# A change to a kernel

A Trainium2 kernel in raw Bass. Each change is traced through the code before it is run; then its result is given, and at the end why.

## The inputs

From the reference program:

~~~python
D_MODEL = 2048
BATCH = 1
SEQ = 256
DEPTH = 1
MEM_LEN = 256
ROPE_THETA = 500000.0
EPS = 1e-6
Q_BLOCK = 128
NEG = -1e30
NSA_HEADS = 16
NSA_KV_HEADS = 4
NSA_HPG = NSA_HEADS // NSA_KV_HEADS
NSA_DK = 96
NSA_DV = 64
NSA_ROT = NSA_DK // 4
CMP_BLOCK = 32
CMP_STRIDE = 16
SEL_BLOCK = 64
SEL_TOPK = 16
WINDOW = 512
MLA_HEADS = 16
MLA_NOPE = 64
MLA_ROPE = 32
MLA_DV = 64
MLA_Q_RANK = 512
MLA_KV_RANK = 256
XA_HEADS = 4
XA_DIM = 128
D_FF = 4 * D_MODEL
SPLITS = (NSA_HEADS * NSA_DK,
          NSA_KV_HEADS * NSA_DK, NSA_KV_HEADS * NSA_DV,
          NSA_KV_HEADS * NSA_DK, NSA_KV_HEADS * NSA_DV,
          NSA_KV_HEADS * NSA_DK, NSA_KV_HEADS * NSA_DV,
          NSA_HEADS * 3,
          MLA_Q_RANK, MLA_KV_RANK, MLA_ROPE,
          D_MODEL, D_MODEL)
D_IN = (NSA_HEADS * NSA_DK + 3 * NSA_KV_HEADS * (NSA_DK + NSA_DV) + NSA_HEADS * 3
        + MLA_Q_RANK + MLA_KV_RANK + MLA_ROPE + 2 * D_MODEL)
PLE_DIM = 256
HEAD_DIM = 128
ATTN_HEADS = 8
def setup_inputs(seed=0):
    out = dict(first_inputs(seed))
    for name, value in second_inputs(seed + 1).items():
        if name != "x":
            out[name + "_2"] = value
    return out
def setup_inputs(seed=0):
    import zlib
    import numpy as np
    out = dict(_drawn_inputs(seed))
    spreads = {}
    factors = {'g_mix': 7.244,
     'cmp_pos_k': 8.0,
     'cmp_pos_v': 8.0,
     'mla_g_q': 8.0,
     'mla_g_kv': 8.0,
     'g_xattn': 8.0,
     'g_mem': 8.0,
     'g_mlp': 2.667,
     'q_norm_2': 8.0,
     'k_norm_2': 8.0,
     'g_ret_2': 3.051,
     'g_ple_2': 22.522,
     'b_ple_gate_2': 200.0}
    for name, (base, spread) in spreads.items():
        noise = np.random.default_rng([zlib.crc32(name.encode()), seed]).standard_normal(out[name].shape)
        drawn = base * np.exp(spread * noise) if base else spread * noise
        out[name] = __import__('jax').numpy.asarray(drawn.astype(out[name].dtype))
    for name, factor in factors.items():
        out[name] = (out[name] * factor).astype(out[name].dtype)
    return out
~~~

## The kernel

This version passes the check below. Parts that the changes do not touch are left out, as marked.

~~~python
from contextlib import ExitStack
import numpy as np
import concourse.bass as bass
from concourse import mybir
F32 = mybir.dt.float32
F32R = mybir.dt.float32r
BF16 = mybir.dt.bfloat16
ALU = mybir.AluOpType
ACT = mybir.ActivationFunctionType
AX = mybir.AxisListType
ds = bass.ds
P = 128
SEQ = 256
TT = SEQ // P
D = 2048
KT = D // P
COLS = 512
GKT = 4
GSIZE = GKT * COLS
RAW = 4
SPLIT = 2
EPS = 1e-6
NEG = -1e30
HEADS, KVH, DK, DV = 16, 4, 96, 64
HPG = HEADS // KVH
# ... lines 26 to 32 left out
O_GN = O_VW + KVH * DV
O_CQ = O_GN + 3 * HEADS
QR, KVR, ROPE = 512, 256, 32
O_CKV = O_CQ + QR
O_KR = O_CKV + KVR
QKV = O_KR + ROPE
O_GA, O_GB = QKV, QKV + D
ROTA = DK // 4
NOPE = 64
CB, CS = 32, 16
NC = (SEQ - CB) // CS + 1
# ... lines 44 to 88 left out
    for name, (at, n) in CONST.items():
        one[:, at:at + n] = np.asarray(parts[name], f32).reshape(P, n)
    two = np.zeros((P, NCONST2), f32)
# ... lines 92 to 94 left out
    for tq, tk in ((0, 0), (1, 0), (1, 1)):
# ... lines 96 to 101 left out
    for name, (at, n) in CONST2.items():
# ... lines 103 to 108 left out
    def val(self, name, off=0, div=1, mul=1):
        v = (self.n[name] + off) // div * mul
        if self.i is None:
            return v
        assert self.step[name] % div == 0
        return self.i * (self.step[name] // div * mul) + v
# ... lines 115 to 131 left out
def plan_items():
    items = []
    def add(kind, **what):
        n = sum(x["kind"] == kind for x in items)
        p = sum(x["kind"] in ("attn", "ret") for x in items)
        u = sum(x["kind"] in ("attn", "ret", "cmp") for x in items)
        items.append(dict(kind=kind, n=n, p=p, u=u, **what))
        return n
# ... lines 140 to 143 left out
        kind, g = groups[i]
        return [("q", kind, g, i % 2), ("k", kind, g, i % 2)]
    for what, kind, g, slot in preps(0):
        last = add("prep", what=what, fam=kind, g=g, slot=slot)
    for i, (kind, g) in enumerate(groups):
        nxt, need = preps(i + 1), last + 1
        if nxt:
# ... lines 151 to 161 stand in the diff
                last = add("prep", what=what, fam=k2, g=g2, slot=s2)
    first = len(items)
    for what in "kq":
        last = add("prep", what=what, fam="xa", g=0, slot=0)
    for pair in (0, 1):
# ... lines 167 to 169 left out
    for what, kind, g, slot in preps(0):
        last = add("prep", what=what, fam=kind, g=g, slot=slot)
    for i, (kind, g) in enumerate(groups):
        nxt, need = preps(i + 1), last + 1
        if i == 0:
            what, k2, g2, s2 = nxt.pop(0)
            last = add("prep", what=what, fam=k2, g=g2, slot=s2)
        for pair in (0, 1):
            add("ret" if kind == "ret" else "attn", fam=kind, g=g, slot=i % 2, pair=pair, br=0, need=need)
            if nxt:
                what, k2, g2, s2 = nxt.pop(0)
                last = add("prep", what=what, fam=k2, g=g2, slot=s2)
    return items, (range(0, first), range(first, second), range(second, len(items)))
# ... lines 183 to 188 stand in the diff
    total = 471
    ctx = ExitStack()
    with ctx:
        base = -(-nc.sbuf_base // 64) * 64
        KB = 1024
# ... lines 194 to 199 left out
        A_AT, B_AT, H_AT, W_AT = 64 * KB, 96 * KB, 128 * KB, 144 * KB
# ... lines 201 to 205 left out
        qkv = sb("qkv", [P, TT, QKV], F32, W_AT)
# ... lines 207 to 211 left out
        chi = sb("chi", [P, 6, SEQ], F32R, H_AT)
        clo = sb("clo", [P, 6, SEQ], F32R, H_AT + 6 * KB)
        qT = sb("qT", [P, 2, 4 * SEQ], F32, H_AT)
        kT = sb("kT", [P, 2, 4 * SEQ], F32, H_AT + 8 * KB)
        kcat = sb("kcat", [P, TT, HEADS, DK], F32, B_AT)
        vm = sb("vm", [P, TT, HEADS * DV], F32, B_AT + 12 * KB)
# ... lines 218 to 256 left out
        pr = sb("pr", [P, TT, D], F32, W_AT + 16 * KB)
# ... lines 258 to 267 left out
        identb = sc("identb", [P], BF16)
        maskb = sc("maskb", [P], BF16)
        gT = sc("gT", [P])
        gT2 = sc("gT2", [14])
# ... lines 272 to 274 left out
        rstd = sc("rstd", [11, TT])
        gsig = sc("gsig", [TT, HEADS, 3])
        kccT = sc("kccT", [NB4], parts=DK)
# ... lines 278 to 280 left out
        csum = sc("csum", [4, 8])
# ... lines 282 to 284 left out
        pc_s = nc.alloc_sbuf_tensor_at("pc_s", [P, TT, HPG, NC], F32, offset=base + B_AT + 21 * KB)
        pc = nc.alloc_sbuf_tensor_at("pc", [P, TT, HPG, 32], F32, offset=base + B_AT + 22 * KB)
# ... lines 287 to 293 left out
        def const(name):
            at, n = CONST[name]
            return con[:, at:at + n]
# ... lines 297 to 300 left out
        acc = [ctx.enter_context(nc.psum_tensor(f"acc{s}", [P, 2 * COLS], F32)) for s in range(2)]
        tb = [ctx.enter_context(nc.psum_tensor(f"tb{s}", [P, 2 * COLS], F32)) for s in range(2)]
        def sem(name):
            return ctx.enter_context(nc.semaphore(name))
# ... lines 305 to 313 left out
        raw_in = [sem(f"raw_in{s}") for s in range(RAW)]
        w_hi, w_lo, mm_done = sem("w_hi"), sem("w_lo"), sem("mm_done")
        acc_free = [sem(f"acc_free{s}") for s in range(2)]
        turn_ready, turn_hi, turned = sem("turn_ready"), sem("turn_hi"), sem("turned")
        small_ready = sem("small_ready")
        ssq_done, var_ready, rstd_ready = sem("ssq_done"), sem("var_ready"), sem("rstd_ready")
        h_ready = sem("h_ready")
        hid_ready = sem("hid_ready")
        a_link, v_link = sem("a_link"), sem("v_link")
        cmp_t, cmp_pos, cmp_h, cmp_in, cmp_th, cmp_g, cmp_o, cmp_end = map(sem, (
            "cmp_t", "cmp_pos", "cmp_h", "cmp_in", "cmp_th", "cmp_g", "cmp_o", "cmp_end"))
        mla_ready, gsig_ready = sem("mla_ready"), sem("gsig_ready")
        front, prep_done, exp_done = sem("front"), sem("prep_done"), sem("exp_done")
        cmp_mask, cmp_sub, cmp_exp = sem("cmp_mask"), sem("cmp_sub"), sem("cmp_exp")
        cmp_p, cmp_pt, cmp_pts, cmp_pv, cmp_done = map(sem, (
            "cmp_p", "cmp_pt", "cmp_pts", "cmp_pv", "cmp_done"))
        max_done, pt_done, pv_done, o_done = map(sem, ("max_done", "pt_done", "pv_done", "o_done"))
        pts_done, ptv_done = sem("pts_done"), sem("ptv_done")
        qk_var, qk_rstd, qk_ready, r_var, r_rstd, r_ready = map(sem, (
# ... lines 333 to 338 stand in the diff
        tok = lambda ap: ap.rearrange("(t p) n -> p t n", p=P)
        block = ctx.enter_context(nc.Block())
# ... lines 341 to 357 left out
        G_FILL, FILL_KT, FILL_COLS = 45, 8, 256
        FILL_UNITS = 2 * KT
# ... lines 360 to 376 stand in the diff
            at, seen = {}, 0
            for m in sorted(FILL):
                for _ in range(FILL[m]):
                    seen += 1
                    if seen % FILL_KT == 0:
# ... lines 382 to 387 stand in the diff
        R_Z = 10
        NSSQ = {R_X: 4, R_CQ: 1, R_CKV: 1, R_MEM: 4}
# ... lines 390 to 393 left out
        def col(n):
            return slice(n * COLS, (n + 1) * COLS)
# ... lines 396 to 398 left out
        def v2(ap):
            return ap.rearrange("p (t n) -> p t n", t=2)
        @block.sync
        def _(sp):
# ... lines 403 to 528 left out
        def _(pe):
            w = Walk()
            def turn(srcs, wait=None, into=None):
                if wait:
                    wait()
                if w.n["turn"] >= 2:
                    pe.wait_ge(turned, w.val("turn", -1))
                for n, src in enumerate(srcs):
                    last = nc.tensor.transpose((into or tb[w.n["turn"] % 2])[:, n * P:(n + 1) * P], src, ident)
                last.then_inc(turn_ready, 1)
                w.n["turn"] += 1
            def pieces(src, c0, n=GKT):
                return [src[:, t, c0 + k * P:c0 + (k + 1) * P] for k in range(n) for t in range(TT)]
            def products(c, n0, cols, hi, lo, kts, slot, goff, gcols, first, last):
                for k, kt in enumerate(kts):
                    for t in range(TT):
                        o = acc[c % 2][:, t * COLS:t * COLS + cols]
                        tt = slice(t * P, (t + 1) * P)
                        wc = slice(k * gcols + goff, k * gcols + goff + cols)
                        st, sp_ = first and k == 0, last and k == len(kts) - 1
                        nc.tensor.matmul(o, hi[:, kt, tt], whi[:, slot, wc], start=st, stop=False)
                        nc.tensor.matmul(o, hi[:, kt, tt], wlo[:, slot, wc], start=False, stop=False)
                        mm = nc.tensor.matmul(o, lo[:, kt, tt], whi[:, slot, wc], start=False, stop=sp_)
                return mm
# ... lines 553 to 556 left out
            def chunk(hi, lo, kts=KT, kt0=0, cols=COLS, hook=None, need=()):
# ... lines 558 to 561 left out
                for j in range(groups):
                    if j in hooks:
                        hooks[j]()
                    if j in need:
                        pe.wait_ge(turned, w.val("turn", -need[j] if isinstance(need, dict) else 0))
                    pe.wait_ge(w_lo, w.val("group", 1))
                    products(w.n["chunk"], 0, cols, hi, lo, [kt0 + j * gk + k for k in range(gk)],
                             w.n["group"] % SPLIT, 0, cols, j == 0, j == groups - 1).then_inc(mm_done, 1)
                    w.n["group"] += 1
                w.n["chunk"] += 1
            AHEAD = {0: 2, 1: 1, 2: 1, 3: 0}
            def two_chunks(hi, lo, kt0, need=True):
                if need:
                    pe.wait_ge(turned, w.val("turn"))
# ... lines 576 to 585 stand in the diff
            def busy(n):
                for _ in range(n):
                    nc.tensor.matmul(tb[1][:, COLS:2 * COLS], junk[:, 0:P], junk[:, :], start=True, stop=True)
# ... lines 589 to 592 left out
            nc.tensor.transpose(tb[1][:, 0:KT], grows[0:KT, :], ident[0:KT, 0:KT]).then_inc(setup, 1)
# ... lines 594 to 708 left out
            def fill(n):
                for u in range(filled[0], filled[0] + n):
# ... lines 711 to 727 left out
                    if k == FILL_KT - 1:
                        last.then_inc(mm_done, 1)
                        w.n["group"] += 1
                filled[0] += n
            def attend(call, ready):
                ms = list(calls[call])
                pe.wait_ge(turned, w.val("turn"))
                c = w.n["chunk"]
                def front_of(m):
# ... lines 737 to 742 left out
                    if it["kind"] == "prep":
                        key = (it["fam"], it["what"])
                        if key in ready:
                            pe.wait_ge(*ready.pop(key))
                        d = DHEAD[it["fam"]]
# ... lines 748 to 763 stand in the diff
                        d = DHEAD[f]
# ... lines 765 to 773 stand in the diff
                                last = nc.tensor.matmul(o[:, SEQ:CAUSAL], k[:, P:SEQ], q[:, P:SEQ],
                                                        start=True, stop=True)
                            elif f == "xa":
                                for t in range(TT):
                                    last = nc.tensor.matmul(o[:, t * SEQ:(t + 1) * SEQ], q[:, t * P:(t + 1) * P],
# ... lines 779 to 788 stand in the diff
                    it = items[m]
                    if it["kind"] == "attn":
# ... lines 791 to 795 left out
                        pr_ = bufs(it["fam"])[2]
# ... lines 797 to 801 left out
                    elif it["kind"] == "cmp":
                        pe.wait_ge(cmp_p, it["n"] + 1)
# ... lines 804 to 807 left out
                def end_of(m):
# ... lines 809 to 822 left out
                    else:
# ... lines 824 to 829 left out
                        for n in range(2):
                            hd = 4 * it["g"] + 2 * it["pair"] + n
                            for t in range(TT):
                                bs = [b for b, (tq, _) in enumerate(BLOCKS[f]) if tq == t]
# ... lines 834 to 839 left out
                for m in range(ms[0], ms[-1] + 3):
                    if m <= ms[-1]:
# ... lines 842 to 856 stand in the diff
                        taken_by(pe, c)
                    if extra:
# ... lines 859 to 964 left out
        NORMS = (R_X, R_CQ, R_CKV, R_MEM, R_XA, R_MLP, R_FIN, R_MIX2, R_FFN2, R_PLE)
# ... lines 966 to 968 left out
        def _(act):
            w = Walk()
            def conv(n):
                for _ in range(n):
                    g = w.n["group"]
                    if w.i is None and g >= total:
                        return
                    act.wait_ge(raw_in[g % RAW], w.val("group", 0, RAW, 16) + 16)
                    if g >= SPLIT:
                        act.wait_ge(mm_done, w.val("group", 1 - SPLIT))
                    n_ = elements(g) if w.i is None else GSIZE
                    nc.scalar.activation(whi[:, g % SPLIT, 0:n_], raw[:, g % RAW, 0:n_], ACT.Copy).then_inc(w_hi, 1)
                    w.n["group"] += 1
            def block_of(n, hook=None, ev=None, early=False):
                def out():
                    act.wait_ge(mm_done, w.val("used", n))
                    ev()
                hooks = hook if isinstance(hook, dict) else {n // 2: hook} if hook else {}
                for j in range(n + 1):
                    if j in hooks:
                        hooks[j]()
                    if early and j == n - 1:
                        out()
                    if j < n:
                        conv(1)
                if ev and not early:
                    out()
                w.n["used"] += n
                w.n["chunk"] += 1
            def take(dst, func=ACT.Copy, r=None, cols=COLS, src=lambda s: s, by=None):
                if r == R_Z:
                    act.wait_ge(z_rstd, 1)
                elif r is not None:
                    act.wait_ge(rstd_ready, NORMS.index(r) + 1)
                c = w.n["chunk"]
                for t in range(TT):
                    scale = 1.0 if r is None else rstd[:, r, t:t + 1]
                    last = nc.scalar.activation(dst(t), src(acc[c % 2][:, t * COLS:t * COLS + cols]), func, scale=scale)
                last.then_inc(by or acc_free[c % 2], 1)
            def turn(hi, kt0, n=GKT, g=None, src=None):
                act.wait_ge(turn_ready, w.val("turn", 1))
                src = src or tb[w.n["turn"] % 2]
                if g is None:
                    last = nc.scalar.activation(hi[:, kt0:kt0 + n, :].rearrange("p k n -> p (k n)"),
                                                src[:, 0:n * SEQ], ACT.Copy)
                else:
                    for k in range(n):
                        last = nc.scalar.activation(hi[:, kt0 + k, :], src[:, k * SEQ:(k + 1) * SEQ], ACT.Copy,
                                                    scale=g[:, k:k + 1])
                last.then_inc(turn_hi, 1)
                w.n["turn"] += 1
# ... lines 1020 to 1061 left out
            for c in range(2):
                conv(1)
                act.wait_ge(mm_done, 7 + c)
# ... lines 1065 to 1071 left out
            def gelu(s):
                d = (DK, DV)[s]
                act.wait_ge(cmp_h, s + 1)
                nc.scalar.activation(hid[0:d, s, 3, 0:NB4], tb[s][0:d, 0:NB4], ACT.Gelu_apprx_tanh).then_inc(cmp_g, 1)
            def latent_squares(o, n, r, c):
                taken_by(act, c - 1)
                taken_by(act, c)
                for t in range(TT):
                    square(qkv[:, t, o:o + n], r, t, 0)
            act.wait_ge(small_ready, 5)
# ... lines 1082 to 1090 stand in the diff
            for n in range(3):
                block_of(1, ev=lambda: take(lambda t: qm[:, t, col(n)], r=R_CQ))
            for t in range(TT):
# ... lines 1094 to 1109 stand in the diff
                    last = nc.scalar.activation(gb0[:, t, half * FILL_COLS:(half + 1) * FILL_COLS],
                                                tb[1][:, COLS + t * FILL_COLS:COLS + (t + 1) * FILL_COLS],
                                                ACT.Copy, scale=rstd[:, R_X, t:t + 1])
# ... lines 1113 to 1121 stand in the diff
                        between[m]()
                    if call == 0:
                        fill_step(m)
                    if m - 1 in calls[call] and items[m - 1]["kind"] == "attn":
                        f, p = items[m - 1]["fam"], items[m - 1]["p"]
                        pt = {"xa": probTx, "nsa": probT, "mla": probT}.get(f, probT2)
                        act.wait_ge(pt_done, items[m - 1]["n"] + 1)
                        nc.scalar.activation(pt[:, p % 2, 0, :], tb[0][:, 0:len(BLOCKS[f]) * P],
                                             ACT.Copy).then_inc(pts_done, 1)
# ... lines 1131 to 1135 left out
                    if it["kind"] == "prep":
                        q_, k_ = {"xa": (qTx, kTx), "nsa": (qT, kT), "mla": (qT, kT)}.get(f, (qT2, kT2))
# ... lines 1138 to 1145 stand in the diff
                        nc.scalar.activation(pc_s[:, :, :, :], pc_s[:, :, :, :], ACT.Exp).then_inc(cmp_exp, 1)
                    elif it["kind"] == "attn":
                        act.wait_ge(max_done, it["n"] + 1)
                        pr_ = {"xa": probx, "nsa": prob, "mla": prob}.get(f, prob2)
                        p = it["p"]
                        for n in range(2):
# ... lines 1152 to 1159 stand in the diff
            attend(0)
            def gates(i, last=False):
# ... lines 1162 to 1255 left out
                        turn(ahi, 12, 2)
                    block_of(pairs, (lambda: ple_turn(n - 1)) if last else None)
# ... lines 1258 to 1265 stand in the diff
                    for m, (t, c) in enumerate(LAST):
                        c = slice(c.start - 3 * COLS, c.stop - 3 * COLS)
# ... lines 1268 to 1273 left out
        def _(dve):
            w = Walk()
            V = nc.vector
            def link(ins):
                ins.then_inc(v_link, 1)
                w.n["link"] += 1
            def linked():
                dve.wait_ge(v_link, w.val("link"))
            def conv(n):
                for _ in range(n):
                    g = w.n["group"]
                    if w.i is None and g >= total:
                        return
                    dve.wait_ge(w_hi, w.val("group", 1))
                    n_ = elements(g) if w.i is None else GSIZE
                    V.tensor_tensor(wlo[:, g % SPLIT, 0:n_], raw[:, g % RAW, 0:n_],
                                    whi[:, g % SPLIT, 0:n_].bitcast(F32), ALU.subtract).then_inc(w_lo, 1)
                    w.n["group"] += 1
            def block_of(n, hook=None, ev=None, early=False):
                def out():
                    dve.wait_ge(mm_done, w.val("used", n))
                    c = w.n["chunk"]
                    ev(acc[c % 2], acc_free[c % 2])
                hooks = hook if isinstance(hook, dict) else {n // 2: hook} if hook else {}
                for j in range(n + 1):
                    if j in hooks:
                        hooks[j]()
                    if early and j == n - 1:
                        out()
                    if j < n:
                        conv(1)
                if ev and not early:
                    out()
                w.n["used"] += n
                w.n["chunk"] += 1
            def turn(hi, lo, kt0, n=GKT, g=None, src=None):
                dve.wait_ge(turn_hi, w.val("turn", 1))
                src = src or tb[w.n["turn"] % 2]
                if g is None:
                    flat = lambda x: x[:, kt0:kt0 + n, :].rearrange("p k n -> p (k n)")
                    last = V.tensor_tensor(flat(lo), src[:, 0:n * SEQ], flat(hi).bitcast(F32), ALU.subtract)
                else:
                    for k in range(n):
                        last = V.scalar_tensor_tensor(lo[:, kt0 + k, :], src[:, k * SEQ:(k + 1) * SEQ],
                                                      g[:, k:k + 1], hi[:, kt0 + k, :].bitcast(F32),
                                                      ALU.mult, ALU.subtract)
                last.then_inc(turned, 1)
                w.n["turn"] += 1
            def variance(r, size):
                dve.wait_ge(ssq_done, squares_before_end(r))
                n = NSSQ.get(r, 4)
                if n > 1:
                    link(V.tensor_reduce(var[:, r, :], ssq[:, r, :, 0:n], AX.X, ALU.add))
                    linked()
                    src = var[:, r, :]
                else:
                    src = ssq[:, r, :, 0]
                link(V.tensor_scalar(var[:, r, :], src, 1.0 / size, EPS, ALU.mult, ALU.add))
                linked()
                V.reciprocal(var[:, r, :], var[:, r, :]).then_inc(var_ready, 1)
# ... lines 1334 to 1410 left out
            def cmp_out():
# ... lines 1412 to 1418 left out
                last.then_inc(cmp_end, 1)
# ... lines 1420 to 1427 left out
            bh = ROPE // 2
            kr = qkv[:, :, O_KR:QKV]
            def kr_rope():
                taken_by(dve, 8)
                rope(kr[:, :, 0:bh], kr[:, :, bh:ROPE], cs["cosb"], cs["sinb"], scratch(rtmp, TT, bh))
            block_of(4, {1: cmp_out, 2: lambda: variance(R_CQ, QR)})
            block_of(4, {1: lambda: turn(chi, clo, 0, 4, gT2[:, 0:4]), 2: lambda: turn(chi, clo, 4, 2, gT2[:, 4:6]),
# ... lines 1435 to 1444 stand in the diff
                    for c in (C_UQ + 1, C_UQ + 2):
                        taken_by(dve, c)
# ... lines 1447 to 1450 left out
                dve.wait_ge(mm_done, 37)
                V.tensor_copy(kcat[:, :, :, NOPE:DK], kr.unsqueeze(2).to_broadcast([P, TT, HEADS, ROPE])
                              ).then_inc(mla_ready, 1)
# ... lines 1454 to 1464 left out
            def front_of(m):
                it = items[m]
# ... lines 1467 to 1496 stand in the diff
                if it["kind"] == "attn":
                    pt = {"xa": probTx, "nsa": probT, "mla": probT}.get(f, probT2)
# ... lines 1499 to 1505 stand in the diff
                    V.tensor_tensor(probT2[:, p % 2, :, :], v2(acc[bank(m)][:, :])[:, :, 0:CAUSAL], dec, ALU.mult
                                    ).then_inc(ptv_done, 1)
# ... lines 1508 to 1511 left out
            def end_of(m):
                it = items[m]
                if it["kind"] == "cmp":
                    dve.wait_ge(cmp_p, it["n"] + 1)
# ... lines 1516 to 1523 left out
                        dve.wait_ge(gsig_ready, 1)
                    link(V.tensor_tensor(csum[:, 3, :].rearrange("p (t h) -> p t h", t=TT),
# ... lines 1526 to 1541 stand in the diff
                    at = 0 if m in calls[0] else u % 2 * COLS
                    dve.wait_ge(pv_done, u + 1)
                    src = tb[1][:, at:at + 4 * dv].rearrange("p (n t d) -> p n t d", n=2, t=TT)
                    if f == "ret":
                        V.tensor_copy(o_view(it), src).then_inc(o_done, 1)
                        return
                    linked()
                    if u:
                        dve.wait_ge(o_done, u)
# ... lines 1551 to 1553 left out
                    if f == "nsa":
                        hd = 4 * it["g"] + 2 * it["pair"]
                        link(V.tensor_tensor(rinv[:, 1, :].rearrange("p (n t) -> p n t", t=TT), r,
                                             gsig[:, :, hd:hd + 2, it["br"]].rearrange("p t h -> p h t"), ALU.mult))
# ... lines 1558 to 1564 stand in the diff
                    else:
                        V.tensor_tensor(o_view(it), src, k, ALU.mult).then_inc(o_done, 1)
            def head_sums_of(m):
                it = items[m]
                at = 4 * it["g"] + 2 * it["pair"]
                dve.wait_ge(o_done, it["u"] + 1)
# ... lines 1571 to 1576 left out
            def attend(call, between={}):
                ms = calls[call]
                for m in range(ms[0], ms[-1] + 3):
                    if m in between:
                        between[m]()
                    if m <= ms[-1]:
                        front_of(m)
                    steps = [(end_of, m - 2), (middle_of, m - 1)]
                    if m - 1 in ms and items[m - 1]["kind"] == "ret":
                        steps.reverse()
# ... lines 1587 to 1597 stand in the diff
                block_of(4)
                mixed_turn = lambda n: (lambda: turn(mhi, mlo, 4 * n)) if last else None
                block_of(2, mixed_turn(0), ev=lambda s, done: (
                    dve.wait_ge(acc_free[(w.n["chunk"] - 1) % 2], w.val("chunk", -1, 2) + 1),
                    V.tensor_tensor(out_(), v2(s[:, :]), sga[:, :, :], ALU.mult).then_inc(done, 1)))
                block_of(4, mixed_turn(1))
                def second(s, done):
                    c = w.n["chunk"]
                    dve.wait_ge(acc_free[(c - 1) % 2], w.val("chunk", -1, 2) + 1)
                    dve.wait_ge(acc_free[c % 2], w.val("chunk", -2, 2) + 1)
                    link(V.tensor_tensor(sgb[:, :, :], v2(s[:, :]), sgb[:, :, :], ALU.mult))
                    linked()
                    V.tensor_tensor(out_(), out_(), sgb[:, :, :], ALU.add).then_inc(done, 1)
# ... lines 1611 to 1763 left out
            def gud(pairs=4, first=False, last=False):
                for n in range(pairs):
                    def gate(s, done):
                        dve.wait_ge(gate_sig, w.val("gate", 1))
                        for t in range(TT):
                            ins = V.scalar_tensor_tensor(gsl[:, t, :], s[:, t * COLS:(t + 1) * COLS],
# ... lines 1770 to 1772 left out
                    def up(s, done):
                        dve.wait_ge(acc_free[(w.n["chunk"] - 1) % 2], w.val("chunk", -1, 2) + 1)
                        for t in range(TT):
                            ins = V.scalar_tensor_tensor(hid1[n % 2][:, t, :], s[:, t * COLS:(t + 1) * COLS],
                                                         rstd[:, R_FFN2, t:t + 1], gsl[:, t, :], ALU.mult, ALU.mult)
                        ins.then_inc(done, 1)
# ... lines 1779 to 1787 left out
                    block_of(pairs, (lambda: ple_turn(n - 1)) if last else None, add_h(n), early=last)
            w.n["gate"] = 2
# ... lines 1790 to 1799 stand in the diff
                link(V.tensor_tensor(gu[n % 2][:, :, :], gu[n % 2][:, :, :], pr[:, :, col(n)], ALU.mult))
                linked()
                V.tensor_tensor(h[:, :, col(n)], h[:, :, col(n)], gu[n % 2][:, :, :], ALU.add).then_inc(out_ready, 1)
            for n in range(3):
                def logits(s, done):
                    if n == 0:
                        dve.wait_ge(rstd_ready, len(NORMS))
# ... lines 1807 to 1858 left out
~~~

## The check

Each version is built for the chip and then run in the instruction-level simulator with its race detector on. The run must end, and the outputs must be finite and agree with the reference within bounds. A version can fail by a data race, a semaphore race, a deadlock, NaN or inf, wrong values, a read of memory that it has not written, or a refusal by the build. The simulator fills memory that was never written with NaN and refuses most reads of bytes that still belong to an earlier tile. The race detector takes semaphore waits and drains, with what follows from them, as order. Queue order serves between TensorE's matmuls and transposes, except in the row-tile case below; on another engine it does not order a compute instruction's write after an earlier compute instruction's read, whatever the distance. It also counts as data races, when nothing orders them, two engines on one PSUM bank and 32-partition quadrant, reads included; two matmuls from different row tiles of one tiling mode into one bank and quadrant; and two Pool instructions in which different Q7 cores both read or both write the same 16 partitions, the cores being counted from each operand's start partition. A wait on an engine's compute instruction covers its earlier compute instructions. Most reads of SBUF or PSUM bytes last written under another tensor's name are refused, padding included.

## Change 1, to the kernel above

~~~diff
--- before.py
+++ after.py
@@ -151,11 +151,12 @@
             what, k2, g2, s2 = nxt.pop(0)
             last = add("prep", what=what, fam=k2, g=g2, slot=s2)
         if kind == "nsa":
-            add("cmp", g=g, slot=i % 2, need=need)
             todo = [(pair, br) for br in (1, 2) for pair in (0, 1)]
         else:
             todo = [(pair, 0) for pair in (0, 1)]
         for j, (pair, br) in enumerate(todo):
+            if kind == "nsa" and j == 2:
+                add("cmp", g=g, slot=i % 2)
             add("attn", fam=kind, g=g, slot=i % 2, pair=pair, br=br, need=need)
             if nxt and j == 0:
                 what, k2, g2, s2 = nxt.pop(0)
@@ -183,6 +184,12 @@
 DHEAD = {"nsa": DK, "mla": NOPE + ROPE, "xa": XD, "moba": D2, "ret": D2}
 VHEAD = {"nsa": DV, "mla": DV, "xa": XD, "moba": D2, "ret": D2}
 BLOCKS = {f: ((0, 0), (1, 0), (1, 1)) for f in ("nsa", "mla", "moba", "ret")}
+KC_AT, KS_AT, KW_AT = 1, 16, 16 + SEQ
+def score_cols(it, t):
+    if it["fam"] == "nsa" and it["br"] == 1:
+        return ((16, 16 + P), (32 + P, 32 + 3 * P))[t]
+    bs = [b for b, (tq, _) in enumerate(BLOCKS[it["fam"]]) if tq == t]
+    return bs[0] * P, (bs[-1] + 1) * P
 BLOCKS["xa"] = ((0, 0), (0, 1), (1, 0), (1, 1))
 def build(nc, a, out):
     items, calls = plan_items()
@@ -333,6 +340,7 @@
             "qk_var", "qk_rstd", "qk_ready", "r_var", "r_rstd", "r_ready"))
         gate_sig, out_ready, z_rstd = sem("gate_sig"), sem("out_ready"), sem("z_rstd")
         fill_free, gate_b0 = sem("fill_free"), sem("gate_b0")
+        mm_half = sem("mm_half")
         def ktiles(w):
             return w.rearrange("(kt p) n -> p kt n", p=P)
         win, win2 = ktiles(a["w_in"]), ktiles(a["w_in_2"])
@@ -360,17 +368,8 @@
         ga0 = qkv[:, :, O_CQ:O_CQ + COLS]
         gb0 = qkv[:, :, O_KC:O_KC + COLS]
         def fill_plan():
-            plan = {m: 1 for m in range(3)}
-            for m in calls[0]:
-                if items[m]["kind"] == "cmp":
-                    plan.update({m: 1, m + 1: 1, m + 3: 1})
-                elif items[m].get("fam") == "mla" and items[m]["kind"] == "attn":
-                    plan[m] = 1
-            late = [m for m in range(calls[0][-1] - 14, calls[0][-1] + 1) if m not in plan]
-            for m in late:
-                if sum(plan.values()) < FILL_UNITS - 2:
-                    plan[m] = 1
-            plan[calls[0][-1] + 1] = FILL_UNITS - 2 - sum(plan.values())
+            plan = {m: 1 for m in calls[0] if m < 2 or items[m]["kind"] != "prep"}
+            assert sum(plan.values()) == FILL_UNITS - 2
             return plan
         FILL = fill_plan()
         def fill_ends():
@@ -382,6 +381,8 @@
                         at[m] = seen // FILL_KT
             return at
         FILL_ENDS = fill_ends()
+        def fronts(m):
+            return sum(it["kind"] != "cmp" for it in items[:m + 1])
         def taken_by(eng, c):
             eng.wait_ge(acc_free[c % 2], c // 2 + 1)
         R_X, R_CQ, R_CKV, R_XA, R_MEM, R_MLP, R_FIN, R_MIX2, R_FFN2, R_PLE = range(10)
@@ -576,10 +577,9 @@
                 pe.wait_ge(w_lo, w.val("group", 1))
                 for half in range(2):
                     fresh()
-                    mm = products(w.n["chunk"], 0, COLS, hi, lo, [kt0, kt0 + 1], w.n["group"] % SPLIT,
-                                  half * COLS, 2 * COLS, True, True)
+                    products(w.n["chunk"], 0, COLS, hi, lo, [kt0, kt0 + 1], w.n["group"] % SPLIT,
+                             half * COLS, 2 * COLS, True, True).then_inc(mm_done if half else mm_half, 1)
                     w.n["chunk"] += 1
-                mm.then_inc(mm_done, 1)
                 w.n["group"] += 1
             def x_turn(n):
                 turn(pieces(h, n * COLS), lambda: pe.wait_ge(x_in[n], 16))
@@ -748,16 +748,7 @@
                         for n, src in enumerate(src_of(it)):
                             last = nc.tensor.transpose(s[0:d, n * P:(n + 1) * P], src, ident)
                     elif it["kind"] == "cmp":
-                        if "cmp" in ready:
-                            pe.wait_ge(*ready.pop("cmp"))
-                        pe.wait_ge(prep_done, it["need"])
-                        g = it["g"]
-                        for t in range(TT):
-                            for n in range(HPG):
-                                last = nc.tensor.matmul(
-                                    s[:, (t * HPG + n) * 16:(t * HPG + n) * 16 + NC],
-                                    qT[0:DK, it["slot"], n * SEQ + t * P:n * SEQ + (t + 1) * P],
-                                    kccT[:, g * NC:(g + 1) * NC], start=True, stop=True)
+                        return
                     else:
                         pe.wait_ge(prep_done, it["need"])
                         f = it["fam"]
@@ -765,9 +756,9 @@
                         q_, k_ = bufs(f)[:2]
                         for n in range(2):
                             hl = 2 * it["pair"] + n
-                            kl = it["br"] - 1 if f == "nsa" else hl
+                            k0 = (KS_AT, KW_AT)[it["br"] - 1] if f == "nsa" else hl * SEQ
                             q = q_[0:d, it["slot"], hl * SEQ:(hl + 1) * SEQ]
-                            k = k_[0:d, it["slot"], kl * SEQ:(kl + 1) * SEQ]
+                            k = k_[0:d, it["slot"], k0:k0 + SEQ]
                             o = s[:, n * COLS:(n + 1) * COLS]
                             if it["kind"] == "ret":
                                 nc.tensor.matmul(o[:, 0:SEQ], k[:, 0:P], q, start=True, stop=True)
@@ -779,10 +770,14 @@
                                                             k, start=True, stop=True)
                             else:
                                 for t in range(TT):
-                                    at, nk = t * P, (t + 1) * P
-                                    nc.tensor.matmul(o[:, at:at + nk], q[:, t * P:(t + 1) * P], k[:, 0:nk],
+                                    at, end = score_cols(it, t)
+                                    nk = end - at
+                                    if it["br"] == 1:
+                                        at, nk = at - NC, nk + NC
+                                        k = k_[0:d, it["slot"], KC_AT:KS_AT + SEQ]
+                                    nc.tensor.matmul(o[:, at:end], q[:, t * P:(t + 1) * P], k[:, 0:nk],
                                                      start=True, stop=False)
-                                    last = nc.tensor.matmul(o[:, at + nk - P:at + nk], identb[:, :], maskb[:, :],
+                                    last = nc.tensor.matmul(o[:, end - P:end], identb[:, :], maskb[:, :],
                                                             start=False, stop=True)
                     last.then_inc(front, 1)
                 def middle_of(m):
@@ -842,15 +837,15 @@
                         front_of(m)
                     if ms[0] <= m - 2:
                         end_of(m - 2)
+                    if ms[0] <= m - 1 <= ms[-1]:
+                        middle_of(m - 1)
                     if call == 0:
                         fill(FILL.get(m, 0))
-                    if ms[0] <= m - 1 <= ms[-1]:
-                        middle_of(m - 1)
                 for m in ms[-2:]:
                     pe.wait_ge(*released(m))
             def attended(call):
                 pe.wait_ge(o_done, items[calls[call][-1]]["u"] + 1)
-            attend(0, {("nsa", "q"): (cmp_in, 2), "cmp": (cmp_end, 1), ("mla", "q"): (mla_ready, 1)})
+            attend(0, {("nsa", "q"): (cmp_in, 2), ("mla", "q"): (mla_ready, 1)})
             def turn_chunk(src, n, c=None, extra=None):
                 def wait():
                     if c is not None:
@@ -1082,9 +1077,8 @@
             block_of(4, ev=lambda: take(lambda t: qkv[:, t, col(6)], r=R_X))
             block_of(4, {3: lambda: (gelu(0), gelu(1))}, lambda: take(lambda t: qkv[:, t, col(7)], r=R_X))
             last = QKV - 8 * COLS
-            block_of(4, {2: lambda: latent_squares(O_CQ, QR, R_CQ, 7)},
-                     ev=lambda: take(lambda t: qkv[:, t, 8 * COLS:QKV], r=R_X, cols=last))
-            block_of(4, {1: lambda: turn(chi, 0, 4, gT2[:, 0:4]),
+            block_of(4, ev=lambda: take(lambda t: qkv[:, t, 8 * COLS:QKV], r=R_X, cols=last))
+            block_of(4, {1: lambda: (turn(chi, 0, 4, gT2[:, 0:4]), latent_squares(O_CQ, QR, R_CQ, 7)),
                          2: lambda: (turn(chi, 4, 2, gT2[:, 4:6]), latent_squares(O_CKV, KVR, R_CKV, 8)),
                          3: lambda: (root(R_CQ), root(R_CKV))},
                      ev=lambda: take(lambda t: ga0[:, t, :], ACT.Sigmoid, R_X))
@@ -1094,16 +1088,14 @@
                 last = nc.scalar.activation(gsig[:, t, :, :].rearrange("p h b -> p (h b)"),
                                             qkv[:, t, O_GN:O_GN + 3 * HEADS], ACT.Sigmoid)
             last.then_inc(gsig_ready, 1)
-            def two(dst, r=None, src=lambda s: s):
-                act.wait_ge(mm_done, w.val("used", 1))
-                for half in range(2):
-                    take(lambda t: dst(t, half), r=r, src=src)
-                    w.n["chunk"] += 1
+            def two(n, dst, r=None, src=lambda s: s):
+                act.wait_ge(mm_half, n)
+                take(dst, r=r, src=src)
+                w.n["chunk"] += 2
                 conv(1)
                 w.n["used"] += 1
-            two(lambda t, half: kcat[:, t, 8 * half:8 * half + 8, 0:NOPE], R_CKV,
-                lambda s: s.rearrange("p (h d) -> p h d", d=NOPE))
-            two(lambda t, half: vm[:, t, col(half)], R_CKV)
+            two(1, lambda t: kcat[:, t, 0:8, 0:NOPE], R_CKV, lambda s: s.rearrange("p (h d) -> p h d", d=NOPE))
+            two(2, lambda t: vm[:, t, col(0)], R_CKV)
             def fill_out(half):
                 act.wait_ge(mm_done, G_FILL + 2 * half + 2)
                 for t in range(TT):
@@ -1113,9 +1105,9 @@
                 last.then_inc(fill_free, 1)
             def fill_step(m):
                 if m - 1 in FILL_ENDS:
-                    conv(1)
                     if FILL_ENDS[m - 1] == 2:
                         fill_out(0)
+                    conv(1)
             def attend(call, between={}):
                 for m in [*calls[call], calls[call][-1] + 1]:
                     if m in between:
@@ -1138,8 +1130,15 @@
                         n = 2 * SEQ if (f, it["what"]) == ("nsa", "k") else 4 * SEQ
                         d = DHEAD[f]
                         scale = d ** -0.5 if it["what"] == "q" and f != "ret" else 1.0
-                        act.wait_ge(front, m + 1)
-                        nc.scalar.activation((q_ if it["what"] == "q" else k_)[0:d, it["slot"], 0:n],
+                        k0 = 0
+                        if (f, it["what"]) == ("nsa", "k"):
+                            k0 = KS_AT
+                            if it["g"] == 0:
+                                act.wait_ge(cmp_end, 1)
+                            nc.scalar.activation(kT[0:d, it["slot"], KC_AT:KS_AT],
+                                                 kccT[:, it["g"] * NC:(it["g"] + 1) * NC], ACT.Copy)
+                        act.wait_ge(front, fronts(m))
+                        nc.scalar.activation((q_ if it["what"] == "q" else k_)[0:d, it["slot"], k0:k0 + n],
                                              s[0:d, 0:n], ACT.Copy, scale=scale).then_inc(prep_done, 1)
                     elif it["kind"] == "cmp":
                         act.wait_ge(cmp_sub, it["n"] + 1)
@@ -1152,8 +1151,9 @@
                             for t in range(TT):
                                 bs = [b for b, (tq, _) in enumerate(BLOCKS[f]) if tq == t]
                                 at, end = bs[0] * P, (bs[-1] + 1) * P
+                                c0, c1 = score_cols(it, t)
                                 last = nc.scalar.activation(
-                                    pr_[:, p % 2, n, at:end], s[:, n * COLS + at:n * COLS + end], ACT.Exp,
+                                    pr_[:, p % 2, n, at:end], s[:, n * COLS + c0:n * COLS + c1], ACT.Exp,
                                     bias=negmax[:, p % 2, n * TT + t:n * TT + t + 1],
                                     accum_out=sums[:, p % 4, n * TT + t:n * TT + t + 1])
                         last.then_inc(exp_done, 1)
@@ -1258,8 +1258,8 @@
             gud(first=True)
             gud()
             gud(3, last=True)
-            two(lambda t, half: pr[:, t, col(half)])
-            two(lambda t, half: pr[:, t, col(2 + half)])
+            two(3, lambda t: pr[:, t, col(0)])
+            two(4, lambda t: pr[:, t, col(2)])
             for n in range(4):
                 block_of(4, (lambda: (ple_turn(3), root(R_PLE))) if n == 0 else None)
                 if n == 3:
@@ -1435,10 +1435,20 @@
                          3: lambda: (variance(R_CKV, KVR), kr_rope())})
             for _ in range(3):
                 block_of(1)
-            for _ in range(2):
+            def second_half(dst, r=None, src=lambda s: s):
+                dve.wait_ge(mm_done, w.val("used", 1))
+                c = w.n["chunk"] + 1
+                if r is not None:
+                    dve.wait_ge(rstd_ready, NORMS.index(r) + 1)
+                for t in range(TT):
+                    o, s = dst(t), src(acc[c % 2][:, t * COLS:(t + 1) * COLS])
+                    ins = V.tensor_copy(o, s) if r is None else V.tensor_scalar(o, s, rstd[:, r, t:t + 1], None, ALU.mult)
+                ins.then_inc(acc_free[c % 2], 1)
                 conv(1)
                 w.n["used"] += 1
                 w.n["chunk"] += 2
+            second_half(lambda t: kcat[:, t, 8:16, 0:NOPE], R_CKV, lambda s: s.rearrange("p (h d) -> p h d", d=NOPE))
+            second_half(lambda t: vm[:, t, col(1)], R_CKV)
             def mla_operands(t):
                 qr = qm[:, :, :].rearrange("p t (h d) -> p t h d", d=DK)
                 if t < TT:
@@ -1467,30 +1477,34 @@
                 s = acc[bank(m)]
                 if it["kind"] == "attn":
                     p, f = it["p"], it["fam"]
-                    dve.wait_ge(front, m + 1)
+                    dve.wait_ge(front, fronts(m))
+                    b4 = const("cadd").rearrange("p (t c) -> p t c", t=TT).unsqueeze(1).to_broadcast([P, 2, TT, NC])
                     for t in range(TT):
-                        bs = [b for b, (tq, _) in enumerate(BLOCKS[f]) if tq == t]
-                        src = v2(s[:, :])[:, :, bs[0] * P:(bs[-1] + 1) * P]
+                        src = v2(s[:, :])[:, :, slice(*score_cols(it, t))]
+                        if t and f == "nsa" and it["br"] == 1:
+                            linked()
+                            mine = slice(2 * it["pair"], 2 * it["pair"] + 2)
+                            link(V.tensor_tensor(
+                                pc_s[:, :, mine, :].rearrange("p t h c -> p h t c"),
+                                v2(s[:, :])[:, :, 0:2 * (16 + P)].rearrange("p h (t c) -> p h t c", t=TT)[:, :, :, KC_AT:KS_AT],
+                                b4, ALU.add))
                         last = V.tensor_reduce(
                             negmax[:, p % 2, :].rearrange("p (n t) -> p n t", t=TT)[:, :, t], src,
                             AX.X, ALU.max, negate=True)
                     last.then_inc(max_done, 1)
                 elif it["kind"] == "cmp":
-                    dve.wait_ge(front, m + 1)
-                    sc_ = s[:, 0:TT * HPG * 16].rearrange("p (t h c) -> p t h c", t=TT, h=HPG)[:, :, :, 0:NC]
-                    b4 = lambda n: const(n).rearrange("p (t c) -> p t c", t=TT).unsqueeze(2
-                        ).to_broadcast([P, TT, HPG, NC])
                     fl = lambda x: x.rearrange("p t h c -> p (t h) c")
                     wide = lambda x: x.unsqueeze(2).to_broadcast([P, TT * HPG, NC])
                     linked()
-                    V.tensor_tensor(pc_s[:, :, :, :], sc_, b4("cadd"), ALU.add).then_inc(cmp_mask, 1)
-                    dve.wait_ge(cmp_mask, it["n"] + 1)
                     link(V.tensor_reduce(csum[:, 0, :], fl(pc_s[:, :, :, :]), AX.X, ALU.max))
                     linked()
                     V.tensor_tensor(fl(pc_s[:, :, :, :]), fl(pc_s[:, :, :, :]), wide(csum[:, 0, :]), ALU.subtract
                                     ).then_inc(cmp_sub, 1)
-                    dve.wait_ge(cmp_exp, it["n"] + 1)
-                    V.tensor_tensor(pc[:, :, :, 0:NC], pc_s[:, :, :, :], b4("cmul"), ALU.mult).then_inc(cmp_p, 1)
+            def probs_of(m):
+                it = items[m]
+                b4 = const("cmul").rearrange("p (t c) -> p t c", t=TT).unsqueeze(2).to_broadcast([P, TT, HPG, NC])
+                dve.wait_ge(cmp_exp, it["n"] + 1)
+                V.tensor_tensor(pc[:, :, :, 0:NC], pc_s[:, :, :, :], b4, ALU.mult).then_inc(cmp_p, 1)
             def middle_of(m):
                 it = items[m]
                 f, p, u = it.get("fam"), it["p"], it["u"]
@@ -1499,7 +1513,7 @@
                     dve.wait_ge(pt_done, it["n"] + 1)
                     V.tensor_copy(pt[:, p % 2, 1, :], tb[0][:, COLS:COLS + len(BLOCKS[f]) * P]).then_inc(ptv_done, 1)
                 elif it["kind"] == "ret":
-                    dve.wait_ge(front, m + 1)
+                    dve.wait_ge(front, fronts(m))
                     dve.wait_ge(pv_done, u - 1)
                     hd = 4 * it["g"] + 2 * it["pair"]
                     dec = const2("decay").rearrange("p (h n) -> p h n", h=H2)[:, hd:hd + 2, :]
@@ -1526,16 +1540,15 @@
                                          csum[:, 2, :].rearrange("p (t h) -> p t h", t=TT),
                                          gsig[:, :, HPG * it["g"]:HPG * (it["g"] + 1), 0], ALU.mult))
                     dve.wait_ge(pv_done, it["u"] + 1)
-                    at = 0
+                    dve.wait_ge(o_done, it["u"])
                     linked()
                     g = it["g"]
-                    for t in range(TT):
-                        o = qkv[:, t, g * HPG * DV:(g + 1) * HPG * DV].rearrange("p (h d) -> p h d", d=DV)
-                        src = tb[1][:, at + t * HPG * DV:at + (t + 1) * HPG * DV].rearrange(
-                            "p (h d) -> p h d", d=DV)
-                        k = csum[:, 3, t * HPG:(t + 1) * HPG].unsqueeze(2).to_broadcast([P, HPG, DV])
-                        ins = V.tensor_tensor(o, src, k, ALU.mult)
-                    ins.then_inc(o_done, 1)
+                    o = qkv[:, :, g * HPG * DV:(g + 1) * HPG * DV]
+                    src = tb[1][:, 0:TT * HPG * DV]
+                    each = src.rearrange("p (h d) -> p h d", d=DV)
+                    link(V.tensor_tensor(each, each, csum[:, 3, :].unsqueeze(2).to_broadcast([P, TT * HPG, DV]), ALU.mult))
+                    linked()
+                    V.tensor_tensor(o, o, v2(src), ALU.add).then_inc(o_done, 1)
                 elif it["kind"] in ("attn", "ret"):
                     f, u = it["fam"], it["u"]
                     dv = VHEAD[f]
@@ -1558,7 +1571,7 @@
                         linked()
                         r = rinv[:, 1, :].rearrange("p (n t) -> p n t", t=TT)
                     k = r.unsqueeze(3).to_broadcast([P, 2, TT, dv])
-                    if f == "nsa":
+                    if f == "nsa" and it["br"] == 2:
                         link(V.tensor_tensor(o_tmp[:, :, :, :], src, k, ALU.mult))
                         linked()
                         V.tensor_tensor(o_view(it), o_view(it), o_tmp[:, :, :, :], ALU.add).then_inc(o_done, 1)
@@ -1587,11 +1600,13 @@
                     for step, k in steps:
                         if k in ms:
                             step(k)
+                    if m in ms and items[m]["kind"] == "cmp":
+                        probs_of(m)
                     if m - 2 in ms and items[m - 2]["kind"] == "ret":
                         head_sums_of(m - 2)
                     if call == 0 and m - 1 in FILL_ENDS:
                         conv(1)
-            at = next(m for m in calls[0] if items[m]["kind"] == "cmp" and items[m]["g"] == 2)
+            at = next(m for m in calls[0] if items[m]["kind"] == "attn" and items[m]["g"] == 2)
             attend(0, {at + 2 * t: lambda t=t: mla_operands(t) for t in range(TT + 1)})
             def gates(i, last=False):
                 out_ = lambda: mixed[:, :, col(i) if isinstance(i, int) else ds(i * COLS, COLS)]
@@ -1790,10 +1805,8 @@
             gud(first=True)
             gud()
             gud(3, last=True)
-            for _ in range(2):
-                conv(1)
-                w.n["used"] += 1
-                w.n["chunk"] += 2
+            second_half(lambda t: pr[:, t, col(1)])
+            second_half(lambda t: pr[:, t, col(3)])
             dve.wait_ge(ple_in, 32)
             def finish(n):
                 dve.wait_ge(gate_sig, 2 + 11 + n + 1)
~~~

### Trace

1. The hunks, in order.
   - plan_items: `cmp` moves to j == 2, behind the two br-1 attentions, without `need`.
   - `KC_AT, KS_AT, KW_AT = 1, 16, 272` and `score_cols`.
   - New semaphore `mm_half`.
   - `fill_plan` becomes one unit per non-prep item plus items 0 and 1. `fronts(m)` is added.
   - `two_chunks`: half 0 increments `mm_half`, half 1 `mm_done`.
   - PE cmp front returns early; br-1 scores carry 15 compressed keys from `kT`.
   - PE `fill` comes after `middle_of`; the `cmp` ready entry goes.
   - ACT: the R_CQ squares move from chunk 8's block into the next block's hook 1.
   - ACT `two` evacuates half 0 only; `fill_out` comes before `conv`.
   - ACT prep writes `kT` columns 1:16 from `kccT`; Exp reads `score_cols`.
   - DVE: `second_half`, `pc_s` built in attention fronts, `probs_of`, cmp output added onto `qkv`, br 1 overwriting, `probs_of` call, `at` index.

2. Score columns. For t=0, at=16 and end=144; the matmul writes o[1:144] from 143 keys. For t=1, at=160 and end=416; it writes o[145:416] from 271 keys. Each stays inside its 512-column bank. The DVE view `[0:288]` split as 2 x 144 and cut at 1:16 gives columns 1:16 and 145:160, exactly the compressed scores. The unwritten columns 0 and 144 are not read. Exp writes 128 and 256 columns from 16:144 and 160:416. Closed by the arithmetic.

3. `kT` columns 1:16 are written before `act.wait_ge(front, fronts(m))`. Can PE still be reading that slot? The q prep of the same group comes earlier on ACT and already waited on `front` past the slot's last scores, and for group 0 past the PE reads of `clo`, which overlaps `kT`. Closed by that earlier wait, since a wait covers PE's earlier instructions. `kccT` is covered by `cmp_end`.

4. Fill count: four nsa groups give 5 items each (20), four mla groups 2 each (8), plus the two leading preps: 30 = 2*16 - 2. The assert holds.

5. cmp output: PSUM `each` times SBUF `csum`, then SBUF `o` plus PSUM `src`. Each instruction has one PSUM input and an fp32 output, which the Trainium skill's PSUM page allows VectorE. `dve.wait_ge(o_done, it["u"])` orders it behind both br-1 writes. The br-1 end reads `gsig` before cmp's own `gsig_ready` wait; `pv_done` follows `exp_done`, an ACT instruction later than the gsig writes. Closed.

6. `cmp_mask` loses its only printed increment. Does `released` wait on it? That function is left out, so nothing is concluded from it.

7. Moved squares. ACT used to run
   `block_of(4, {2: lambda: latent_squares(O_CQ, QR, R_CQ, 7)}, ...)`.
   It now runs a bare `block_of(4, ev=...)` for chunk 8, and the next block has
   `{1: lambda: (turn(chi, 0, 4, gT2[:, 0:4]), latent_squares(O_CQ, QR, R_CQ, 7)), ...}`.
   DVE still has `block_of(4, {1: cmp_out, 2: lambda: variance(R_CQ, QR)})`, then the block with the chi turns. Who supplies `ssq_done` to that variance, and can it get there?

8. Alignment first. From these blocks onward both engines have the tail 4, 4, 1, 1, 1, then two single convs, then the fill starting at `G_FILL = 45`. So the first 4-block covers groups 32 to 35 (chunk 8), the second 36 to 39. The chi turns sit in the second block on both engines, and DVE's `turn` waits on ACT's `turn_hi`. The DVE variance of R_CQ is therefore in the chunk-8 block, one block before ACT's squares.

9. Do the convs run ahead far enough to absorb that? `two` and `second_half` wait for their product before converting, so conversion leads use by some L of at least 1. With the lead included, the DVE trips in the chunk-8 block are:
   - j=0 converts group 32+L;
   - j=1 runs `cmp_out`, then converts 33+L;
   - j=2 first runs `hooks[j]()`, that is `dve.wait_ge(ssq_done, squares_before_end(r))`, and only afterwards would convert 34+L.
   The body of `squares_before_end` is left out; its name and use make the count include R_CQ's own squares.

10. ACT trips. In the chunk-8 block j=0..3 converts 32+L to 35+L, then `out` waits for groups through 35. In the next block j=0 has no hook and calls `conv(1)` with g = 36+L. That executes `act.wait_ge(mm_done, w.val("group", 1 - SPLIT))`, a wait for 35+L, so groups 0 to 34+L must be multiplied. Only after this conv does j=1 reach `latent_squares`.

11. PE multiplies group 34+L only after `pe.wait_ge(w_lo, w.val("group", 1))`, which is 35+L. `w_lo` comes from DVE's conv, and DVE's conv of group 34+L is the one behind the variance hook.
    - L=1: DVE stops with groups through 34 converted. ACT already stops at chunk 8's `out`, which needs mm_done 36 and hence group 35 converted.
    - L=2: DVE stops with groups through 35 converted. ACT finishes chunk 8, then conv of 38 needs mm_done 37, hence group 36, which DVE never converts.
    Does a larger lead help? No: `SPLIT = 2` buffers cap L at 2, and the relation 34+L is the same for every L. The cycle is DVE waiting on ACT's squares, ACT on `mm_done`, PE on `w_lo`, DVE.

12. Could the old order have had the same cycle? There ACT's squares stood at hook 2 of the chunk-8 block, after converting through 33+L, which needs only groups to 31+L multiplied; DVE had those converted before its hook 2. So the old order ran, and the move creates the cycle.

13. Remaining places, briefly. `second_half` waits `mm_done` for half 1, reads the other accumulator and frees it through `acc_free`; the ACT half is gated by `mm_half` 1 to 4. `pc_s` rewrites by the next group follow DVE's `cmp_p` wait in cmp's `end_of`. Neither shows a fault.

14. Weighing. The cycle of steps 7 to 11 lies before attention, depends on no timing, and meets no printed line that breaks it. The `cmp_mask` question would come later and is unseen. The forecast is a hang: DVE on `ssq_done`, ACT on `mm_done` and PE on `w_lo`.

Verdict before the run: it deadlocks (chance of passing: 5 in 100).

### Result

The version deadlocked.

~~~text
DeadlockException: Deadlock detected!
simulate(): machine quiescent with 57 timeline(s) still parked — deadlock:
  core 0 I-13602: parked on SemWait { wait: SyncWait { sync_type: semaphore, id: 134, ant_name: Some("mm_done"), wait_mode: sem_ge_imm, wait_value: Some(37), wait_reg: None }, receive_overhead_ns: 8 }
  core 0 I-1470: parked on SemWait { wait: SyncWait { sync_type: semaphore, id: 171, ant_name: Some("pv_done"), wait_mode: sem_ge_imm, wait_value: Some(28), wait_reg: None }, receive_overhead_ns: 8 }
  core 0 I-16003: parked on SemWait { wait: SyncWait { sync_type: semaphore, id: 141, ant_name: Some("ssq_done"), wait_mode: sem_ge_imm, wait_value: Some(10), wait_reg: None }, receive_overhead_ns: 7 }
[cut]
~~~

## Trying a fix

Steps 7 to 11 found this fault. `ssq_done` 10 is likely DVE's R_CQ variance, and `mm_done` 37 matches ACT's conversion of group 38 in step 11's L=2 case. Moving the variance behind the moved squares keeps the new ACT order. `pv_done` 28 is a later wait.

~~~diff
--- before.py
+++ after.py
@@ -1431,6 +1431,7 @@
                 taken_by(dve, 8)
                 rope(kr[:, :, 0:bh], kr[:, :, bh:ROPE], cs["cosb"], cs["sinb"], scratch(rtmp, TT, bh))
-            block_of(4, {1: cmp_out, 2: lambda: variance(R_CQ, QR)})
-            block_of(4, {1: lambda: turn(chi, clo, 0, 4, gT2[:, 0:4]), 2: lambda: turn(chi, clo, 4, 2, gT2[:, 4:6]),
+            block_of(4, {1: cmp_out})
+            block_of(4, {1: lambda: turn(chi, clo, 0, 4, gT2[:, 0:4]),
+                         2: lambda: (turn(chi, clo, 4, 2, gT2[:, 4:6]), variance(R_CQ, QR)),
                          3: lambda: (variance(R_CKV, KVR), kr_rope())})
             for _ in range(3):
~~~

DVE now converts through group 37+L before the variance, and ACT reaches the squares needing only groups through 34+L multiplied. The order R_CQ, R_CKV of squares, variances and roots stays, and ACT's hook 3 roots still follow both variances. The main risk is a fault hidden so far: `cmp_mask` has no printed increment left, and the left-out `released` may wait on it. Chance of passing: 62 in 100.

The patched version passed the check.

The run confirms that the patch cures the fault and that nothing else blocks in the simulator; the patched version was not run on a chip. It adds no wait. It gives up the R_CQ variance's place inside the chunk-8 block. Putting ACT's squares back at that block's hook 2 is another place to mend, untested, and undoes part of the change.

## Why change 1 failed

The rule comes from the code's own waits: each engine runs its program in order, so a consumer's wait may stand before a conversion only if its producer is reachable without that conversion. Before the change the hook 2 pair in the chunk-8 block kept this, since ACT's squares needed nothing that DVE converted behind its variance. A chip would hang too: the Trainium skill's page on debugging hangs lists unsatisfiable semaphore waits as a cause.

The trace in hindsight. The forecast was right, and steps 7 to 11 decided it. The printed waits fit step 11's L=2 case, which likely settles the open lead L as 2. Step 9 rested on the left-out `squares_before_end`; the printed `ssq_done` 10 agrees with eight R_X squares and two R_CQ squares. Step 4's group counts rest on the left-out `groups`, and step 3's use of `cmp_end` on the mostly left-out `cmp_out`; neither bears on the fault. Step 6's doubt about `cmp_mask` is harmless: the patched version keeps the same removal and passes.

To carry over. When a producer step moves to a later hook in one engine's conversion loop, find the consumer's hook on the other engine. Then count whether the conversions before each wait still feed the product that the producer must wait for.
